# A change to a kernel

A Trainium2 kernel in raw Bass. Each change is traced through the code before it is run; then its result is given, and at the end why.

## The inputs

From the reference program:

~~~python
D_MODEL = 1024
BATCH = 1
SEQ = 256
DEPTH = 1
GLA_HEADS = 4
GLA_DK = 128
GLA_DV = 256
GLA_RANK = 16
GLA_TAU = 16.0
GLA_CHUNK = 64
MOBA_HEADS = 8
MOBA_DH = 64
MOBA_BLOCK = 256
MOBA_TOPK = 3
MOBA_Q_CHUNK = 16
REL_BUCKETS = 32
REL_MAX_DIST = 128
D_FF = 2816
CONV_W = 3
EPS = 1e-6
N_BRANCHES = 2
NEG_INF = -1e30
GLA_QK_W = GLA_HEADS * GLA_DK
GLA_V_W = GLA_HEADS * GLA_DV
MOBA_W = MOBA_HEADS * MOBA_DH
IN_SPLITS = (GLA_QK_W, GLA_QK_W, GLA_V_W, GLA_V_W, GLA_RANK, MOBA_W, MOBA_W, MOBA_W, N_BRANCHES * D_MODEL)
D_IN = 2 * GLA_QK_W + 2 * GLA_V_W + GLA_RANK + 3 * MOBA_W + N_BRANCHES * D_MODEL
D_MIX = D_MODEL
SB_HEADS = 8
SB_HEAD_DIM = 64
SB_WIDTH = SB_HEADS * SB_HEAD_DIM
POOL_WINDOWS = (2, 4, 8, 16)
POOL_GROUPS = len(POOL_WINDOWS)
POOL_WIDTH = D_MIX - SB_WIDTH
POOL_GROUP_DIM = POOL_WIDTH // POOL_GROUPS
IN_PROJ_COLS = 3 * SB_WIDTH + POOL_WIDTH
Q_BLOCK = 128
N_MEM = 256
MEM_HEADS = 4
MEM_HEAD_DIM = D_MODEL // MEM_HEADS
N_EXPERTS = 32
TOP_K = 4
def setup_inputs(seed=0):
    out = dict(first_inputs(seed))
    for name, value in second_inputs(seed + 1).items():
        if name != "x":
            out[name + "_2"] = value
    for name, value in third_inputs(seed + 2).items():
        if name != "x":
            out[name + "_3"] = value
    return out
def setup_inputs(seed=0):
    import zlib
    import numpy as np
    out = dict(_drawn_inputs(seed))
    spreads = {}
    factors = {'g_mem_q_2': 3.033,
     'b_expert_in_2': 5.637,
     'b_expert_out_2': 5.234,
     'l0_ffn1_norm_3': 3.948,
     'l0_a_q_norm_3': 8.0,
     'l0_a_k_norm_3': 8.0,
     'l0_idx_k_norm_3': 4.017,
     'l0_b_q_norm_3': 6.838,
     'l0_b_k_norm_3': 7.09,
     'l0_b_lq1_3': 3.402,
     'l0_b_lk1_3': 4.471,
     'l0_b_subln_3': 5.632,
     'l0_mem_norm_3': 8.0,
     'l0_mem_src_norm_3': 8.0,
     'l0_mem_q_norm_3': 8.0,
     'l0_mem_k_norm_3': 8.0,
     'l0_ffn2_norm_3': 7.668,
     'l1_ffn1_norm_3': 8.0,
     'l1_mix_norm_3': 8.0,
     'l1_c_q_norm_3': 8.0,
     'l1_c_k_norm_3': 8.0,
     'l1_c_rel_bias_3': 2.872,
     'l1_mem_norm_3': 8.0,
     'l1_mem_src_norm_3': 8.0,
     'l1_mem_q_norm_3': 8.0,
     'l1_mem_k_norm_3': 8.0,
     'l1_ffn2_norm_3': 28.255}
    for name, (base, spread) in spreads.items():
        noise = np.random.default_rng([zlib.crc32(name.encode()), seed]).standard_normal(out[name].shape)
        drawn = base * np.exp(spread * noise) if base else spread * noise
        out[name] = jnp.asarray(drawn.astype(out[name].dtype))
    for name, factor in factors.items():
        out[name] = (out[name] * factor).astype(out[name].dtype)
    return out
~~~

## The kernel

This version passes the check below. Parts that the changes do not touch are left out, as marked.

~~~python
import math
from contextlib import ExitStack
import numpy as np
import concourse.bass as bass
from concourse import mybir
F32 = mybir.dt.float32
ALU = mybir.AluOpType
ACT = mybir.ActivationFunctionType
AX_X = mybir.AxisListType.X
P = 128
T = 256
D = 1024
KT = D // P
CH = 4096
SLOTS = 5
# ... lines 16 to 18 left out
E = 32
LOT = 64
TOP = 4
MORE_LOTS = T * TOP // LOT
LAST_PAIR = E // 2 - 1
TAB = 512
MIX_HEADS, T5_HEADS, BAND_HEADS = 8, 12, 16
def layout(parts):
    at, out = 0, {}
# ... lines 28 to 167 left out
        self.filled, self.emptied = filled, emptied
# ... lines 169 to 178 left out
    def wait_filled(self, eng, key):
        bank, n = self.of[key]
        eng.wait_ge(self.filled[bank], n + 1)
        return bank
# ... lines 183 to 185 left out
def build(nc, stream, small_d, const_d, onehot_d, x_d, mem2_d, mem3_d, b_down_d, tables_d, out_d):
    n_chunks = stream.shape[0]
    with ExitStack() as ctx:
        def sb(name, cols, parts=P):
            return ctx.enter_context(nc.sbuf_tensor(f"sb_{name}", [parts, cols], F32))
        W = [sb(f"weights{s}", CH) for s in range(SLOTS)]
        X, H, SQ = sb("x", KT * T), sb("h", KT * T), sb("squares", KT * T)
        Q, K, O, R = sb("q", KT * T), sb("k", KT * T), sb("o", KT * T), sb("r", KT * T)
        V = sb("v", 3072)
        A = sb("a", 8192)
        EX, TR = sb("ex", 1024), sb("tr", 1024)
        RSTD, RSTD_X, BOTH_GAINS = sb("rstd", T + 2), sb("rstd_x", T), sb("both_gains", 18)
        ST, SM, REV = sb("stats", 64), sb("softmax_stats", 32), sb("reversal", P)
        NUMS = ctx.enter_context(nc.sbuf_tensor("sb_numbers", [P, 1 + MORE_LOTS], mybir.dt.int32))
        small, const = sb("small", N_SMALL), sb("const", N_CONST)
        PS = [ctx.enter_context(nc.psum_tensor(f"ps{b}", [P, 512], F32)) for b in range(8)]
        sems = {}
        def sem(name):
            if name not in sems:
# ... lines 205 to 211 stand in the diff
            return small[:, lo + a:hi if b is None else lo + b]
        def C(name, a=0, b=None):
            lo, hi = CONST[name]
            return const[:, lo + a:hi if b is None else lo + b]
# ... lines 216 to 219 left out
        ident, ones, block64 = C("ident"), C("ones"), C("block64")
        eps6, eps5, eps6_8, eps6_m, eps_both = (C("eps", i, i + 1) for i in range(5))
        FACTOR, TOKEN_FACTOR = RSTD[:, 0:T], [RSTD[:, T + t:T + t + 1] for t in range(2)]
        SOURCE2 = A[:, 22 * T:30 * T]
# ... lines 224 to 230 stand in the diff
            return dict(name=name, src=src, n=KT, group=KT, mat=ones, inv=1.0 / D, eps=eps, gain=gain, dst=dst)
        def gain_of(name, each=True):
            return lambda i: S(name, i if each else 0, (i if each else 0) + 1)
        NORMS, norm_number, squares_number = {}, {}, {}
# ... lines 235 to 246 left out
        def squares_free(eng, name):
            if name in LATE:
                eng.wait_ge(sem("squares_summed"), LATE[name] + 1)
            elif NORMS[name]["dst"] is None:
# ... lines 251 to 254 left out
        norm(dict(name="n_gla", src=O, n=8, group=2, mat=ones, inv=1 / 256, eps=eps6, gain=gain_of("gla_out"), dst=O))
        late(full("n_ffn", X, gain_of("norm_ffn"), H))
        late(dict(full("n_memkv2", SOURCE2, gain_of("g_mem_kv"), SOURCE2, eps5), factors=RSTD_X))
        late(dict(full("n_mem3", O, None, None), factors=RSTD_M))
        late(dict(full("n_mix2", X, lambda i: BOTH_GAINS[:, i:i + 1], H, eps_both),
                  first=dict(name="n_final", gain=gain_of("norm_final"), eps=eps6, then=1e-5)))
        norm(dict(name="n_sb", src=O, n=4, group=4, mat=ones, inv=1 / 512, eps=eps5, gain=gain_of("g_sb"), dst=O))
        norm(dict(name="n_pool", src=O[:, 4 * T:], n=4, group=4, mat=ones, inv=1 / 512, eps=eps5,
                  gain=gain_of("g_pool"), dst=O[:, 4 * T:]))
# ... lines 264 to 305 left out
        for l in ("l0", "l1"):
            ATT[f"{l}_mem"] = dict(heads=4, dh=128, bias=None,
                                   q=lambda h, t: [Q[:, h * T + t * P:h * T + t * P + P]], k=lambda h: [tile(R, h)],
                                   v=lambda h, s: V[:, 2048 + s * 512 + 128 * h:2048 + s * 512 + 128 * h + 128],
                                   factor=True,
                                   out=lambda h: tile(O, h))
        def ex(h):
            return (EX if h % 4 < 2 else SQ[:, 1024:2048])[:, (h % 2) * 512:(h % 2) * 512 + 512]
        def keys(causal, t):
            return slice(t * T, t * T + (P if causal and t == 0 else T))
        def tr(h):
            return TR[:, (h % 2) * 512:(h % 2) * 512 + 512]
        def stat(kind, h):
            c = {"max": 0, "nmax": 8, "sum": 16, "rec": 24}[kind] + 2 * (h % 4)
            return SM[:, c:c + 2]
        GLA = dict(EP=A[:, 4096:5120], EN=A[:, 5120:6144], KE=A[:, 6144:7168], KTOK=A[:, 7168:8192],
                   LOGA=SQ[:, 0:1024], T1=SQ[:, 1024:2048], ALR=O[0:33, 0:T], AT=TR[:, :])
        STATE = [None, R[:, 0:1024], R[:, 1024:2048], A[:, 5120:6144]]
        GATES = A[:, 4096:8192]
# ... lines 325 to 334 left out
        def stick(h, kind):
            at = (4 * (h % 2) + kind) * 512
            return A[:, at:at + STICK]
        POOLED, POOL_B = TR[:, 0:4 * T], EX[:, 0:4 * T]
        LOGIT, LOGIT_B, TOP4 = O[:, 0:72], [O[:, 900 + 40 * t:936 + 40 * t] for t in range(2)], O[:, 80:96]
        TOP_OF = [ST[:, 32 + 8 * t:40 + 8 * t] for t in range(2)]
        GATE_TOK, GATE_EXP, CHOSEN, PLACE = O[:, 160:224], O[:, 224:288], O[:, 288:352], O[:, 352:416]
        ROUTER_BIAS = O[:, 420:420 + E]
        TOP8, ZERO, IDX_W = ST[:, 32:40], ST[:, 56:58], ST[:, 40:56]
        H_TOK = R
        PAIR = 2 * LOT
        UPS = Q
        XG, HID = K[:, 0:KT * PAIR], K[:, KT * PAIR:2 * KT * PAIR]
        UPS_T = [V[:, 1024 * i:1024 * i + 512] for i in range(2)]
        SIG_T = [V[:, 1024 * i + 512:1024 * i + 768] for i in range(2)]
# ... lines 350 to 356 stand in the diff
        TURNED = [(2, 1), (0, 1), (3, 2), (0, 2)]
        RESULT = [(2, 2), (1, 2)]
        GATES_TURNED = (0, 3)
        class Lots:
            def __init__(self, tag, filled, emptied, base, loaded, loaded_base, freed):
                self.tag, self.filled, self.emptied, self.base = tag, filled, emptied, base
                self.loaded, self.loaded_base, self.freed = loaded, loaded_base, freed
            def sem(self, name):
                return sem(f"{self.tag}_{name}")
            def fill(self, i, bank, k):
                return i * PAIR_FILLS[bank] + (self.base[bank] + k)
            def wait_filled(self, eng, i, fill):
# ... lines 369 to 378 stand in the diff
            return 4 * (pair // 2) + pair % 2 + 2 * j
        SCORE, LEFT, LAM = A[:, 6144:6656], A[:, 6656:7168], R[:, 5 * T:5 * T + 128]
        COMBINED = [(Q[:, 0:1024], Q[:, 1024:2048], K[:, 0:1024]), (K[:, 1024:2048], O[:, 0:1024], O[:, 1024:2048])]
        TOKEN_SUMS, KEPT = [V[:, i * 512:(i + 1) * 512] for i in range(4)], [V[:, (8 + i) * T:(9 + i) * T] for i in range(4)]
        PROJECTED = [("q", 1), ("k", 0), ("k", 1), ("v", 0), ("v", 1)]
        FOUR_SPARE = [O[:, 0:1024], O[:, 1024:2048], V[:, 2048:3072], EX[:, :]]
        SUMS_AT = {"l0": A[:, 6144:8192], "l1": R[:, 0:2048]}
        PROJECT_KEPT = [TR[:, i * T:(i + 1) * T] for i in range(4)]
# ... lines 387 to 395 left out
        PARTIAL = [V[:, 2048:2560], V[:, 2560:3072]]
        block = ctx.enter_context(nc.Block())
        @block.tensor
        def _(pe):
# ... lines 400 to 405 left out
            def mm(out, lhsT, rhs, start, stop, skip=False):
                ins = pe.matmul(out, lhsT, rhs, start=start, stop=stop, skip_group_check=skip)
                if pending[0]:
                    pending[0] = 0
                    ins.then_inc(released, 1)
                    return None
                return ins
            def next_chunk():
                c = chunk[0]
                chunk[0] += 1
                moe_end = MOE_FIRST + MOE_CHUNKS * E
                if c < MOE_FIRST:
                    slot, nth = c % SLOTS, c // SLOTS
                else:
                    slot = (c - moe_end) % SLOTS
# ... lines 421 to 423 left out
                else:
                    pe.wait_ge(loaded[slot], 16 * (nth + 1))
# ... lines 426 to 433 left out
            def fm(name, src, chunks, pairs=False, norm=None, between={}):
                for c in range(chunks):
                    w = next_chunk()
                    for u in range(2):
                        b = ring_bank((name, 2 * c + u))
                        for m in range(2):
                            col = m * 256 + u * P if pairs else (2 * u + m) * P
                            for k in range(KT):
                                if norm and c == u == m == 0 and k % 2 == 0:
                                    norm_part(pe, norm, k // 2)
                                if name == "qa" and c == u == m == 0 and k == 4:
                                    pe.wait_ge(loaded[0], 16)
# ... lines 446 to 587 left out
            def softmax(name):
                a = ATT[name]
                n = a["heads"]
                for i in range(n + 3):
                    if i < n:
# ... lines 593 to 595 left out
                        for t in range(2 if biased else 0):
                            cols = keys(causal, t)
# ... lines 598 to 600 left out
                        for t in range(2):
                            qs, ks = a["q"](i, t), a["k"](i)
                            cols = keys(causal, t)
# ... lines 604 to 615 left out
            def softmax_pairs(name, fill=lambda p: None):
                a = ATT[name]
                n = a["heads"] // 2
                for p in range(n + 3):
                    if p < n:
                        bs = [ring_bank((name, "logits", 2 * p + e)) for e in range(2)]
                        for e in range(2):
                            for t in range(2):
                                cols = keys(True, t)
# ... lines 625 to 628 left out
                        for t in range(2):
                            cols = keys(True, t)
# ... lines 631 to 710 left out
            def project_seven(l, i):
# ... lines 712 to 722 left out
                def raw(k_half, n_half):
                    at = lambda k: (4 * k_half + k) * 512 + n_half * T
# ... lines 725 to 727 left out
                def tokens(t_half, k_half):
                    at = lambda k: (4 * k_half + k) * T + t_half * P
# ... lines 730 to 757 left out
            def down_seven(name, ready):
                for c, tiles_ in enumerate(DOWN_TILES):
# ... lines 760 to 766 left out
                    def raw(k_half, n_half):
                        at = lambda k, m: (k_half * half_n + k) * D + n_half * 512 + m * P
# ... lines 769 to 771 left out
                    def tokens(t_half, k_half):
                        at = lambda k: (tiles_[0] + k_half * half_n + k) * T + t_half * P
# ... lines 774 to 804 left out
            def memory(l, qn, q_chunks):
# ... lines 806 to 839 left out
                def onward(ks):
# ... lines 841 to 850 left out
                    for k, m in order:
                        ins = mm(PS[4 + m // 2][:, (m % 2) * T:(m % 2 + 1) * T],
                                 w[:, (k % 4) * D + m * P:(k % 4) * D + (m + 1) * P], O_tiles[k],
# ... lines 854 to 880 left out
                else:
# ... lines 882 to 890 left out
                    result(1)
                    onward([1])
                    turned(3)
# ... lines 894 to 900 stand in the diff
                oh = A[:, 0:3 * TAB]
                b = ring_bank("tab0")
                mm(PS[b][0:MIX_HEADS, :], S("tab_mix")[0:33, :], oh[0:33, 0:TAB], True, True).then_inc(banks.filled[b], 1)
# ... lines 904 to 1085 left out
            for t in range(2):
                ins = pe.transpose(PS[b][0:E, t * P:(t + 1) * P], GATE_TOK[:, t * E:(t + 1) * E], ident)
            ins.then_inc(banks.filled[b], 1)
            banks.wait_emptied(pe, "gates_turned")
# ... lines 1090 to 1096 stand in the diff
            def spread(last=False):
                for m in range(KT):
                    ins = pe.matmul(PS[4 + m // 2][:, (m % 2) * T:(m % 2 + 1) * T], Y_TOK[:, m * P:(m + 1) * P],
# ... lines 1100 to 1116 stand in the diff
                    for q in range(4):
                        ins = pe.transpose(ps[:, q * PAIR:(q + 1) * PAIR], UPS[:, c * 512 + q * P:c * 512 + (q + 1) * P], ident)
                    ins.then_inc(L.filled[TURNED[c][0]], 1)
                pe.wait_ge(L.sem("picked"), i + 1)
                for g, fill in enumerate(GATHERED):
                    ps = begin(fill)
                    for q in range(4):
                        for t in range(2):
                            d = 4 * g + q
                            ins = pe.matmul(ps[:, q * PAIR:(q + 1) * PAIR], H_TOK[:, t * D + d * P:t * D + (d + 1) * P],
                                            PICK[:, t * PAIR:(t + 1) * PAIR], start=t == 0, stop=t == 1)
                    ins.then_inc(L.filled[fill[0]], 1)
                begin(MULTIPLIED[0])
                begin(MULTIPLIED[1])
                for fill in GATHERED:
                    L.wait_emptied(pe, i, fill)
                own = [slice(e * LOT, (e + 1) * LOT) for e in range(2)]
                freed = [0]
                def release(ins):
                    freed[0] += 1
                    ins.then_inc(L.freed, 1)
                for c in range(4):
                    w = [weights(), weights()]
                    ps = begin(MULTIPLIED[c])
# ... lines 1141 to 1147 stand in the diff
                                release(ins)
                    ins.then_inc(L.filled[MULTIPLIED[c][0]], 1)
                    if c:
                        turn(c - 1)
# ... lines 1152 to 1154 left out
                for c in range(2):
                    w = [weights(), weights()]
                    if c == 0:
                        pe.wait_ge(L.sem("hidden"), i * 4 + 2)
                    for k in range(4 * c, 4 * c + 4):
                        if k == 4:
                            pe.wait_ge(L.sem("hidden"), i * 4 + 3)
                        if k == 6:
                            pe.wait_ge(L.sem("hidden"), i * 4 + 4)
# ... lines 1164 to 1170 stand in the diff
                                if k == 4 * c + 3 and n == 1 and e == 0:
                                    release(ins)
                                if k == KT - 1 and e == 1:
                                    ins.then_inc(L.filled[RESULT[n][0]], 1)
                    if c == 0:
                        turn(3)
                pe.wait_ge(L.sem("picked_gates"), i + 1)
# ... lines 1178 to 1180 left out
                    if t == 0:
                        release(ins)
                ins.then_inc(L.filled[GATES_TURNED[0]], 1)
                assert freed[0] == 2 * MOE_CHUNKS
# ... lines 1185 to 1192 stand in the diff
                for t in range(2):
                    ins = pe.matmul(PS[0][0:E, 0:2], CHOSEN[:, t * E:(t + 1) * E], ones[:, 0:2], start=t == 0, stop=t == 1)
                ins.then_inc(sem("more_sums"), 1)
                pe.wait_ge(sem("more_steps"), 1)
                pe.matmul(PS[0][0:E, 0:2], C("strict")[0:E, 0:E], MORE[:, 8:10], start=True, stop=True
                          ).then_inc(sem("more_sums"), 1)
                pe.wait_ge(sem("more_steps"), 2)
                pe.matmul(PS[0][:, 0:MORE_LOTS], ones[0:E, :], MORE_E, start=True, stop=True)
                pe.matmul(PS[0][:, MORE_LOTS:2 * MORE_LOTS], ones[0:E, :], MORE_W, start=True, stop=True
                          ).then_inc(sem("more_sums"), 1)
# ... lines 1203 to 1212 stand in the diff
            results_copied(first_lots, E // 2)
            spread(last=True)
            ring[0] = 0
            for l in ("l0", "l1"):
# ... lines 1217 to 1226 left out
                if l == "l0":
# ... lines 1228 to 1243 left out
                    for t in range(2):
                        for hp in range(0, 4, 2):
                            bs = [banks.begin(pe, ("idx", t, hp + m), 4 + hp + m) for m in range(2)]
                            for j in range(2):
                                for m, b in enumerate(bs):
# ... lines 1249 to 1296 left out
                down(f"{l}_w_out", tiles(O, 8), {1: lambda: pe.wait_ge(sem("subln_scaled"), 1)} if l == "l0" else {},
# ... lines 1298 to 1301 left out
        def _(act):
# ... lines 1303 to 1327 left out
            def squares_only(name, ready):
# ... lines 1329 to 1332 left out
                for part in range(norm_parts(name)):
                    ready(act, part)
                    cols = slice(2 * part * T, min(2 * part + 2, n["n"]) * T)
                    if "first" in n:
                        for i in (2 * part, 2 * part + 1):
                            act.activation(tile(SQ, i), tile(n["src"], i), ACT.Square, scale=n["first"]["gain"](i))
                        act.activation(R[:, cols], n["src"][:, cols], ACT.Square).then_inc(sem("norm_squares"), 1)
                    else:
                        act.activation(SQ[:, cols], n["src"][:, cols], ACT.Square).then_inc(sem("norm_squares"), 1)
# ... lines 1342 to 1359 left out
            def late_root(name):
                n = NORMS[name]
                b = banks.wait_filled(act, (name, 0))
                cols = slice(T if name == "n_moe" else 0, T if name == "n_memkv2" else T + 2)
# ... lines 1364 to 1372 left out
            def exps(slot, b, causal, factor=None):
                for t in range(2):
                    cols = keys(causal, t)
# ... lines 1376 to 1551 left out
            for j in range(FT):
                if j in (3, 9):
                    name = {3: "n_memkv2", 9: "n_mem3"}[j]
                    squares_only(name, lambda eng, part: eng.wait_ge(sem(f"{name}_loaded"), 16))
# ... lines 1556 to 1618 left out
            def pair(i, L):
                def copy_of(fill, dst, cols=512):
                    L.wait_filled(act, i, fill)
                    act.activation(dst, PS[fill[0]][:, 0:cols], ACT.Copy).then_inc(L.emptied[fill[0]], 1)
                def sigmoid(c):
                    act.wait_ge(L.sem("gate"), i * 4 + (c + 1))
                    act.activation(SIG_T[c % 2], UPS_T[c % 2][:, 0:256], ACT.Sigmoid, scale=1.702).then_inc(L.sem("sigmoid"), 1)
                for g, fill in enumerate(GATHERED):
                    copy_of(fill, XG[:, g * 512:(g + 1) * 512])
                for c in range(4):
                    copy_of(MULTIPLIED[c], UPS[:, c * 512:(c + 1) * 512])
                    if c:
                        sigmoid(c - 1)
                sigmoid(3)
                for n in range(2):
                    copy_of(RESULT[n], Y_TOK[:, n * 512:(n + 1) * 512])
                copy_of(GATES_TURNED, SPREAD, cols=T)
            with act.Fori(0, LAST_PAIR) as i:
                pair(i, first_lots)
            with act.If(act.value_load(NUMS[0:1, 0:1]) > LOT):
                act.wait_ge(sem("more_listed"), 1)
                for b in range(4):
                    act.sem_inc(more_lots.emptied[b], 1)
# ... lines 1642 to 1703 left out
        def _(dve):
# ... lines 1705 to 1735 left out
            def late_norm(name, x_part, meanwhile=lambda: None):
# ... lines 1737 to 1760 left out
                cols = slice(T if name == "n_moe" else 0, T + 2)
                dve.reciprocal(RSTD[:, cols], RSTD[:, cols]).then_inc(sem("factors"), 1)
# ... lines 1763 to 1850 left out
            def sum_tokens(sums_=TOKEN_SUMS):
                part = lambda t, k: H[:, :].rearrange("p (k t) -> p k t", t=T)[:, 4 * k:4 * k + 4, t * P:(t + 1) * P]
                s1, s2, s3, s4 = [s.rearrange("p (k t) -> p k t", t=P) for s in sums_]
                done = sem("tokens_summed")
                for dst, a, b, op in ((s1, part(1, 0), part(1, 1), ALU.add), (s2, s1, part(0, 0), ALU.subtract),
                                      (s3, part(0, 0), part(1, 0), ALU.subtract), (s4, part(0, 1), s2, ALU.subtract)):
                    token_steps[0] += 1
                    dve.tensor_tensor(dst, a, b, op).then_inc(done, 1)
                    dve.wait_ge(done, token_steps[0])
            def combine(name, c):
                slot, nth = seven_at[name, c]
                dve.wait_ge(loaded[slot], 16 * (nth + 1))
# ... lines 1863 to 1865 left out
            def combine_parts(part, t1, t2, t4, g):
                done = sem("combined")
                dve.tensor_tensor(t1, part(0, 1), part(0, 0), ALU.subtract).then_inc(done, 1)
                dve.tensor_tensor(part(0, 1), part(1, 1), part(0, 1), ALU.subtract).then_inc(done, 1)
                dve.wait_ge(done, 4 * g + 1)
                dve.tensor_tensor(t2, part(1, 1), t1, ALU.subtract).then_inc(done, 1)
                dve.wait_ge(done, 4 * g + 3)
                dve.tensor_tensor(t4, part(1, 0), t2, ALU.subtract).then_inc(done, 1)
            def project_combine(l, i):
                part, c = PROJECTED[i]
                slot, nth = seven_at[f"{l}_{part}", c]
                dve.wait_ge(loaded[slot], 16 * (nth + 1))
                quarter = lambda k, n: W[slot][:, :].rearrange("p (k n) -> p k n", n=512)[:, 4 * k:4 * k + 4, n * T:(n + 1) * T]
                t1, t2, t4 = [t.rearrange("p (k n) -> p k n", n=T) for t in project_buffers(i)]
                done, g, n = sem("combined"), seven_number[f"{l}_{part}", c], combined_number[f"{l}_{part}", c]
                dve.tensor_tensor(t1, quarter(0, 1), quarter(0, 0), ALU.subtract).then_inc(done, 1)
                dve.tensor_tensor(quarter(0, 1), quarter(1, 1), quarter(0, 1), ALU.subtract).then_inc(done, 1)
                dve.wait_ge(done, 4 * n + 1)
                if i:
                    dve.wait_ge(sem("products"), 3 * g - 1)
                dve.tensor_tensor(t2, quarter(1, 1), t1, ALU.subtract).then_inc(done, 1)
                dve.wait_ge(done, 4 * n + 3)
                if i:
                    dve.wait_ge(sem("products"), 3 * g)
                dve.tensor_tensor(t4, quarter(1, 0), t2, ALU.subtract).then_inc(done, 1)
            def project_out(l, i):
# ... lines 1892 to 1895 left out
                def out(role, kept, t, n):
                    b, _ = banks.of[name, role, c]
                    if part == "v":
                        at = t * 1024 + c * 512 + n * T
# ... lines 1900 to 1919 left out
            def down_sums(name, c, acts):
                tiles_ = DOWN_TILES[c]
                half_n = len(tiles_) // 2
                slot, nth = seven_at[name, c]
                dve.wait_ge(loaded[slot], 16 * (nth + 1))
# ... lines 1925 to 1932 left out
                done = sem("acts_summed")
                for dst, a, b, op in ((s1, part(1, 0), part(1, 1), ALU.add), (s2, s1, part(0, 0), ALU.subtract),
                                      (s3, part(0, 0), part(1, 0), ALU.subtract), (s4, part(0, 1), s2, ALU.subtract)):
                    act_steps[0] += 1
                    dve.tensor_tensor(dst, a, b, op).then_inc(done, 1)
                    dve.wait_ge(done, act_steps[0])
# ... lines 1939 to 2069 left out
            at = GLA["AT"].rearrange("p (n i) -> p n i", i=P)
# ... lines 2071 to 2099 left out
            dve.tensor_tensor(O[:, :], O[:, :], R[:, :], ALU.mult).then_inc(sem("gla_out"), 1)
# ... lines 2101 to 2173 left out
            for i in range(8 + 2):
                if i < 8:
# ... lines 2176 to 2180 left out
                    sp = stick(i, 2)
                    link(dve.scalar_tensor_tensor(out=sp, in0=PS[b][:, 0:STICK], scalar=0.0, in1=t1, op0=ALU.max, op1=ALU.add))
                    dve.tensor_tensor(ls, sp, C("strict"), ALU.mult).then_inc(sem("sb_stay"), 1)
                    dve.tensor_tensor(t1, PS[b][:, 0:STICK], sp, ALU.subtract).then_inc(banks.emptied[b], 1)
# ... lines 2185 to 2253 left out
            dve.tensor_copy(NUMS[:, 0:1], ST[:, 30:31]).then_inc(sem("counted"), 1)
            dve.wait_ge(sem("counted"), 1)
            def pick(i, L, e, place):
                for t in range(2):
                    for s in range(2):
                        at = t * PAIR + s * LOT
                        ins = dve.tensor_scalar(PICK[:, at:at + LOT], C("number"), place(s, t), None, ALU.is_equal)
                ins.then_inc(L.sem("picked"), 1)
                dve.wait_ge(L.filled[GATES_TURNED[0]], L.fill(i, GATES_TURNED[0], 0))
                for t in range(2):
                    for s in range(2):
                        at = t * PAIR + s * LOT
                        ins = dve.tensor_scalar(PICK_G[:, at:at + LOT], C("number"), place(s, t),
                                                GATE_TOK[:, bass.ds(e(s) + t * E, 1)], ALU.is_equal, ALU.mult)
                ins.then_inc(L.sem("picked_gates"), 1)
            def hidden(i, L, e):
                for c in range(4):
                    L.wait_filled(dve, i, TURNED[c])
# ... lines 2272 to 2278 left out
                    ins.then_inc(L.emptied[TURNED[c][0]], 1)
                    L.wait_emptied(dve, i, TURNED[c])
                    dve.tensor_scalar(g, g, 7.0, None, ALU.min).then_inc(L.sem("gate"), 1)
                    dve.tensor_scalar(u, u, 7.0, -7.0, ALU.min, ALU.max).then_inc(L.sem("up"), 1)
                    dve.wait_ge(L.sem("up"), i * 4 + (c + 1))
                    dve.scalar_tensor_tensor(out=u, in0=u, scalar=1.0, in1=g, op0=ALU.add, op1=ALU.mult
                                             ).then_inc(L.sem("gate_up"), 1)
                    dve.wait_ge(L.sem("gate_up"), i * 4 + (c + 1))
                    dve.wait_ge(L.sem("sigmoid"), i * 4 + (c + 1))
                    dve.tensor_tensor(HID[:, c * 256:(c + 1) * 256], u, SIG_T[c % 2], ALU.mult
                                      ).then_inc(L.sem("hidden"), 1)
            def first_lots_pair(i):
                expert = lambda s: i * 2 + s
# ... lines 2292 to 2295 left out
            with dve.If(dve.value_load(NUMS[0:1, 0:1]) > LOT):
# ... lines 2297 to 2322 left out
                dve.tensor_copy(NUMS[:, 1:1 + MORE_LOTS], PS[0][:, 0:MORE_LOTS]).then_inc(sem("more_listed"), 1)
                dve.wait_ge(sem("more_listed"), 1)
                dve.wait_ge(more_lots.filled[GATES_TURNED[0]], 1)
                with dve.Fori(0, MORE_LOTS // 2) as i:
                    lot_experts = [dve.value_load(NUMS[0:1, bass.ds(i * 2 + (1 + s), 1)], min_val=0, max_val=E - 1)
                                   for s in range(2)]
                    expert = lambda s: lot_experts[s]
# ... lines 2330 to 2337 left out
                more_lots.wait_filled(dve, MORE_LOTS // 2 - 1, GATES_TURNED)
            first_lots_pair(LAST_PAIR)
            x_part = x_added_part("moe")
            for l in ("l0", "l1"):
# ... lines 2342 to 2355 left out
                dve.wait_ge(sem(f"bias{nb}_loaded"), 32)
# ... lines 2357 to 2381 left out
                if l == "l0":
# ... lines 2383 to 2408 left out
                    for i in range(4 + 1):
# ... lines 2410 to 2428 left out
                        for m in range(2 if i < 4 else 0):
                            b = banks.wait_filled(dve, ("diff", "logits", i, m))
                            slot = 2 * i + m
# ... lines 2432 to 2436 left out
                    for t in range(2):
                        cols = keys(True, t)
                        ins = dve.tensor_tensor(LEFT[:, cols], LEFT[:, cols], SCORE[:, cols], ALU.not_equal)
                    link(ins)
                    for t in range(2):
                        cols = keys(True, t)
                        dve.tensor_scalar(ATT["dsa"]["mask"][:, cols], LEFT[:, cols], -1.0, -NEG, ALU.add, ALU.mult
# ... lines 2444 to 2447 left out
                    dve.tensor_scalar(O[:, 4 * T:], O[:, 4 * T:], 1.0 - LAMBDA_INIT, None, ALU.mult).then_inc(sem("subln_scaled"), 1)
# ... lines 2449 to 2457 left out
        def _(sp):
            def load(c, slot, dst):
                sp.dma_start(dst, stream[c]).then_inc(loaded[slot], 16)
            sp.dma_start(small[:, 0:ALL_GAINS], small_d[:, 0:ALL_GAINS]).then_inc(sem("gains_loaded"), 16)
            sp.dma_start(X[:, 0:4 * T], x_d[:, 0:4 * T]).then_inc(sem("x_loaded"), 16)
            sp.dma_start(W[0][:, 0:CH // 2], stream[0][:, 0:CH // 2]).then_inc(sem("first_half_loaded"), 16)
            sp.dma_start(X[:, 4 * T:], x_d[:, 4 * T:]).then_inc(sem("x_rest_loaded"), 16)
            sp.dma_start(W[0][:, CH // 2:], stream[0][:, CH // 2:]).then_inc(loaded[0], 16)
            sp.dma_start(const[:, :], const_d).then_inc(sem("const_loaded"), 16)
            sp.dma_start(small[:, ALL_GAINS:], small_d[:, ALL_GAINS:]).then_inc(sem("small_loaded"), 16)
            for c in range(1, SLOTS):
                load(c, c, W[c][:, :])
            whole = MOE_FIRST // SLOTS
            with sp.Fori(1, whole) as i:
                for s in range(SLOTS):
                    sp.wait_ge(released, i * SLOTS + (s + 1 - SLOTS))
                    load(i * SLOTS + s, s, W[s][:, :])
# ... lines 2475 to 2516 stand in the diff
                for s in range(SLOTS):
                    sp.wait_ge(released, i * SLOTS + (tail + s + 1 - SLOTS))
                    load(i * SLOTS + (tail + s), s, W[s][:, :])
            for c in range(tail + whole * SLOTS, n_chunks):
                sp.wait_ge(released, c - SLOTS + 1)
                load(c, (c - tail) % SLOTS, W[(c - tail) % SLOTS][:, :])
        @block.gpsimd
        def _(pool):
            pool.wait_ge(sem("x_rest_loaded"), 16)
            pool.dma_start(REV[:, :], onehot_d[:, 2 * TAB:2 * TAB + P]).then_inc(sem("onehot_loaded"), 16)
            pool.dma_start(A[:, 0:3 * TAB], onehot_d).then_inc(sem("onehot_loaded"), 16)
            for i, (n, src) in enumerate(((MIX_HEADS, EX[0:MIX_HEADS, 0:512]), (T5_HEADS, EX[0:T5_HEADS, 512:1024]),
                                          (BAND_HEADS, TR[0:BAND_HEADS, 0:512]))):
# ... lines 2530 to 2532 left out
            def load_bias(i, n, ready):
                ready()
                dst = A[:, 0:n * 512].rearrange("p (h q k) -> p h q k", h=n, q=2)
                for t in range(2):
                    src = bass.AP(tensor=tables_d.tensor, offset=i * 16 * TAB + P - P * t, ap=[[1, P], [TAB, n], [1, T]])
                    pool.dma_start(dst[:, :, t, :], src).then_inc(sem(f"bias{i}_loaded"), 16)
            def store():
                for part in (0, 2):
                    x_part_added(pool, "l1_ffn2_down", part)
                    cols = slice(part * 2 * T, (part + 2) * 2 * T)
                    pool.dma_start(out_d[:, cols], X[:, cols]).then_inc(sem("stored"), 16)
# ... lines 2544 to 2548 left out
            pool.dma_start(O[:, :], mem3_d).then_inc(sem("n_mem3_loaded"), 16)
# ... lines 2550 to 2580 left out
~~~

## The check

Each version is built for the chip and then run in the instruction-level simulator with its race detector on. The run must end, and the outputs must be finite and agree with the reference within bounds. A version can fail by a data race, a semaphore race, a deadlock, NaN or inf, wrong values, a read of memory that it has not written, or a refusal by the build. The simulator fills memory that was never written with NaN and refuses most reads of bytes that still belong to an earlier tile.

## Change 1, to the kernel above

~~~diff
--- before.py
+++ after.py
@@ -205,7 +205,7 @@
                 sems[name] = ctx.enter_context(nc.semaphore(name))
             return sems[name]
         banks = Banks([sem(f"bank{b}_filled") for b in range(8)], [sem(f"bank{b}_emptied") for b in range(8)])
-        loaded = [sem(f"slot{s}_loaded") for s in range(SLOTS + 1)]
+        loaded = [sem(f"slot{s}_loaded") for s in range(SLOTS + 3)]
         released = sem("chunks_released")
         def S(name, a=0, b=None):
             lo, hi = SMALL[name]
@@ -224,7 +224,9 @@
         RSTD_M = S("w_alr", 0, T + 2)
         FACTOR_M, TOKEN_FACTOR_M = RSTD_M[:, 0:T], [RSTD_M[:, T + t:T + t + 1] for t in range(2)]
         RQ, NEG_RQ = ST[:, 0:8], ST[:, 8:16]
-        moe_slots = W + [A[:, 0:CH]]
+        moe_slots = [[w[:, :]] for w in W] + [[A[:, 0:CH]], [A[:, CH:2 * CH]],
+                                              [EX[:, :], TR[:, :], V[:, 2048:3072], O[:, 1024:2048]]]
+        MOE_SLOTS = len(moe_slots)
         MOE_FIRST = 35 + 14
         MOE_CHUNKS = 6
         def full(name, src, gain, dst, eps=eps6):
@@ -350,7 +352,7 @@
         Y_TOK, SPREAD = SQ[:, D:2 * D], SQ[:, 4 * PAIR:4 * PAIR + T]
         PICK, PICK_G = SQ[:, 0:2 * PAIR], SQ[:, 2 * PAIR:4 * PAIR]
         PAIR_CHUNKS = [(s, c) for c in range(MOE_CHUNKS) for s in range(2)]
-        moe_order = [(MOE_FIRST + j) % SLOTS for j in range(SLOTS)] + [SLOTS]
+        moe_order = [(MOE_FIRST + j) % SLOTS for j in range(SLOTS)] + list(range(SLOTS, MOE_SLOTS))
         PAIR_FILLS = [4, 3, 3, 3]
         GATHERED = [(3, 0), (2, 0)]
         MULTIPLIED = [(0, 0), (1, 0), (3, 1), (1, 1)]
@@ -369,10 +371,10 @@
                 eng.wait_ge(self.filled[fill[0]], self.fill(i, *fill) + 1)
             def wait_emptied(self, eng, i, fill):
                 eng.wait_ge(self.emptied[fill[0]], self.fill(i, *fill) + 1)
-        first_lots = Lots("expert", banks.filled, banks.emptied, [0] * 4, loaded, [0] * (SLOTS + 1), released)
+        first_lots = Lots("expert", banks.filled, banks.emptied, [0] * 4, loaded, [0] * MOE_SLOTS, released)
         more_lots = Lots("more", [sem(f"more_bank{b}_filled") for b in range(4)],
                          [sem(f"more_bank{b}_emptied") for b in range(4)], [1] * 4,
-                         [sem(f"more_slot{i}_loaded") for i in range(SLOTS + 1)], [0] * (SLOTS + 1), sem("more_chunks_released"))
+                         [sem(f"more_slot{i}_loaded") for i in range(MOE_SLOTS)], [0] * MOE_SLOTS, sem("more_chunks_released"))
         MORE, MORE_OFF, MORE_POS = O[0:E, 416:448], O[:, 448:464], O[:, 464:468]
         MORE_OH, MORE_W, MORE_E = O[0:E, 768:816], O[0:E, 816:832], O[0:E, 832:848]
         def index_head(pair, j):
@@ -894,7 +896,8 @@
                     result(2)
                     result(3)
                     onward([2, 3])
-            loads_before_tail = [sum(1 for c in range(MOE_FIRST) if c % SLOTS == s) + E for s in range(SLOTS)]
+            loads_before_tail = [sum(1 for c in range(MOE_FIRST) if c % SLOTS == s) + MOE_CHUNKS * E // MOE_SLOTS
+                                 for s in range(SLOTS)]
             def bias_tables():
                 pe.wait_ge(sem("small_loaded"), 16)
                 pe.wait_ge(sem("onehot_loaded"), 32)
@@ -1090,7 +1093,7 @@
             pe.wait_ge(sem("b_down_loaded"), 16)
             assert chunk[0] == MOE_FIRST and not pending[0]
             first_lots.base[:] = banks.fills[0:4]
-            first_lots.loaded_base[:] = [sum(1 for c in range(MOE_FIRST) if c % SLOTS == s) for s in range(SLOTS)] + [0]
+            first_lots.loaded_base[:] = [sum(1 for c in range(MOE_FIRST) if c % SLOTS == s) for s in range(SLOTS)] + [0] * (MOE_SLOTS - SLOTS)
             for t in range(2):
                 for u in range(2):
                     banks.wait_emptied(pe, ("h_tok", t, u))
@@ -1100,17 +1103,20 @@
                                     SPREAD, start=False, stop=last, skip_group_check=True)
                     if last and m % 2:
                         ins.then_inc(banks.filled[4 + m // 2], 1)
-            def pair(i, L):
+            def pair(d, p, L):
+                i = d * 2 + p
                 used = [0]
                 def begin(fill):
                     pe.wait_ge(L.emptied[fill[0]], L.fill(i, *fill))
                     return PS[fill[0]]
                 def weights():
-                    n = used[0]
+                    n = 2 * MOE_CHUNKS * p + used[0]
                     used[0] += 1
-                    slot = moe_order[n % MOE_CHUNKS]
-                    pe.wait_ge(L.loaded[slot], (i * 2 + (n // MOE_CHUNKS + L.loaded_base[slot] + 1)) * 16)
-                    return moe_slots[slot]
+                    slot = moe_order[n % MOE_SLOTS]
+                    parts = moe_slots[slot]
+                    pe.wait_ge(L.loaded[slot], (d * 3 + (n // MOE_SLOTS + L.loaded_base[slot] + 1)) * (16 * len(parts)))
+                    width = CH // len(parts)
+                    return lambda at, cols: parts[at // width][:, at % width:at % width + cols]
                 def turn(c):
                     L.wait_emptied(pe, i, MULTIPLIED[c])
                     ps = begin(TURNED[c])
@@ -1141,7 +1147,7 @@
                     for k in range(KT):
                         for e in range(2):
                             ins = pe.matmul(ps[own[e], :], XG[:, k * PAIR + e * LOT:k * PAIR + (e + 1) * LOT],
-                                            w[e][:, k * 512:(k + 1) * 512], start=k == 0, stop=k == KT - 1)
+                                            w[e](k * 512, 512), start=k == 0, stop=k == KT - 1)
                             if k == 0 and e == 0 and c:
                                 release(ins)
                             if k == KT - 1 and e == 0:
@@ -1164,7 +1170,7 @@
                         for n in range(2):
                             for e in range(2):
                                 ins = pe.matmul(ps[n][own[e], :], HID[:, k * PAIR + e * LOT:k * PAIR + (e + 1) * LOT],
-                                                w[e][:, (k % 4) * D + n * 512:(k % 4) * D + (n + 1) * 512],
+                                                w[e]((k % 4) * D + n * 512, 512),
                                                 start=k == 0, stop=k == KT - 1, skip_group_check=True)
                                 if k == 4 * c and n == 0 and e == 0:
                                     release(ins)
@@ -1185,8 +1191,10 @@
             def results_copied(L, n):
                 for b in range(4):
                     pe.wait_ge(L.emptied[b], n * PAIR_FILLS[b] + L.base[b])
-            with pe.Fori(0, LAST_PAIR) as i:
-                pair(i, first_lots)
+            with pe.Fori(0, LAST_PAIR // 2) as d:
+                pair(d, 0, first_lots)
+                pair(d, 1, first_lots)
+            pair(LAST_PAIR // 2, 0, first_lots)
             results_copied(first_lots, LAST_PAIR)
             pe.wait_ge(sem("counted"), 1)
             with pe.If(pe.value_load(NUMS[0:1, 0:1]) > LOT):
@@ -1203,10 +1211,11 @@
                 pe.wait_ge(sem("more_listed"), 1)
                 for b in range(4):
                     pe.sem_inc(more_lots.filled[b], 1)
-                with pe.Fori(0, MORE_LOTS // 2) as i:
-                    pair(i, more_lots)
+                with pe.Fori(0, MORE_LOTS // 4) as d:
+                    pair(d, 0, more_lots)
+                    pair(d, 1, more_lots)
                 results_copied(more_lots, MORE_LOTS // 2)
-            pair(LAST_PAIR, first_lots)
+            pair(LAST_PAIR // 2, 1, first_lots)
             for b in range(4):
                 banks.skip(b, PAIR_FILLS[b] * (E // 2))
             chunk[0] += MOE_CHUNKS * E
@@ -2475,42 +2484,51 @@
             for c in range(whole * SLOTS, MOE_FIRST):
                 sp.wait_ge(released, c - SLOTS + 1)
                 load(c, c % SLOTS, W[c % SLOTS][:, :])
-            at = lambda n: MOE_FIRST + PAIR_CHUNKS[n][0] * MOE_CHUNKS + PAIR_CHUNKS[n][1]
-            for n in range(2 * MOE_CHUNKS):
-                slot = moe_order[n % MOE_CHUNKS]
+            at = lambda n: MOE_FIRST + n // (2 * MOE_CHUNKS) * (2 * MOE_CHUNKS) + (
+                PAIR_CHUNKS[n % (2 * MOE_CHUNKS)][0] * MOE_CHUNKS + PAIR_CHUNKS[n % (2 * MOE_CHUNKS)][1])
+            def load_parts(c, slot, done):
+                width = CH // len(moe_slots[slot])
+                for j, part in enumerate(moe_slots[slot]):
+                    sp.dma_start(part, stream[c][:, j * width:(j + 1) * width]).then_inc(done, 16)
+            def load_pair(d, p):
+                for n in range(2 * MOE_CHUNKS * p, 2 * MOE_CHUNKS * (p + 1)):
+                    slot = moe_order[n % MOE_SLOTS]
+                    sp.wait_ge(released, d * (4 * MOE_CHUNKS) + (MOE_FIRST + n + 1 - MOE_SLOTS))
+                    load_parts(d * (4 * MOE_CHUNKS) + at(n), slot, loaded[slot])
+            for n in range(4 * MOE_CHUNKS):
+                slot = moe_order[n % MOE_SLOTS]
                 if n < SLOTS:
                     sp.wait_ge(released, MOE_FIRST + n - SLOTS + 1)
                 elif n == SLOTS:
                     x_added(sp, "w_out2")
-                else:
-                    sp.wait_ge(released, MOE_FIRST + n - MOE_CHUNKS + 1)
-                load(at(n), slot, moe_slots[slot][:, :])
-            def load_pair(i):
-                for n in range(2 * MOE_CHUNKS):
-                    slot = moe_order[n % MOE_CHUNKS]
-                    sp.wait_ge(released, i * (2 * MOE_CHUNKS) + (MOE_FIRST + n + 1 - MOE_CHUNKS))
-                    load(i * (2 * MOE_CHUNKS) + at(n), slot, moe_slots[slot][:, :])
-            with sp.Fori(1, LAST_PAIR) as i:
-                load_pair(i)
+                elif n == SLOTS + 2:
+                    banks.wait_filled(sp, ("mem2_o", 3))
+                elif n >= MOE_SLOTS:
+                    sp.wait_ge(released, MOE_FIRST + n - MOE_SLOTS + 1)
+                load_parts(at(n), slot, loaded[slot])
+            with sp.Fori(1, LAST_PAIR // 2) as d:
+                load_pair(d, 0)
+                load_pair(d, 1)
+            load_pair(LAST_PAIR // 2, 0)
             tail = MOE_FIRST + MOE_CHUNKS * E
             sp.wait_ge(sem("counted"), 1)
             with sp.If(sp.value_load(NUMS[0:1, 0:1]) > LOT):
                 sp.wait_ge(sem("more_listed"), 1)
                 sp.wait_ge(released, tail - 2 * MOE_CHUNKS)
                 sp.sem_inc(more_lots.freed, MOE_CHUNKS)
-                with sp.Fori(0, MORE_LOTS // 2) as i:
-                    lot_experts = [sp.value_load(NUMS[0:1, bass.ds(i * 2 + (1 + s), 1)], min_val=0, max_val=E - 1)
-                                   for s in range(2)]
-                    for n, (s, c) in enumerate(PAIR_CHUNKS):
-                        slot = moe_order[n % MOE_CHUNKS]
-                        sp.wait_ge(more_lots.freed, i * (2 * MOE_CHUNKS) + (n + 1))
-                        sp.dma_start(moe_slots[slot][:, :], stream[lot_experts[s] * MOE_CHUNKS + (MOE_FIRST + c)]
-                                     ).then_inc(more_lots.loaded[slot], 16)
+                with sp.Fori(0, MORE_LOTS // 4) as d:
+                    for p in range(2):
+                        lot_experts = [sp.value_load(NUMS[0:1, bass.ds(d * 4 + (2 * p + 1 + s), 1)], min_val=0, max_val=E - 1)
+                                       for s in range(2)]
+                        for n, (s, c) in enumerate(PAIR_CHUNKS, 2 * MOE_CHUNKS * p):
+                            slot = moe_order[n % MOE_SLOTS]
+                            sp.wait_ge(more_lots.freed, d * (4 * MOE_CHUNKS) + (n + 1))
+                            load_parts(lot_experts[s] * MOE_CHUNKS + (MOE_FIRST + c), slot, more_lots.loaded[slot])
                 sp.wait_ge(more_lots.freed, MOE_CHUNKS * (MORE_LOTS + 1))
-            load_pair(LAST_PAIR)
+            load_pair(LAST_PAIR // 2, 1)
             for s in range(SLOTS):
                 j = moe_order.index(s)
-                sp.wait_ge(released, tail - MOE_CHUNKS + j + 1)
+                sp.wait_ge(released, tail - MOE_SLOTS + j + 1)
                 load(tail + s, s, W[s][:, :])
             whole = (n_chunks - tail) // SLOTS
             with sp.Fori(1, whole) as i:
~~~

### Trace

1. Hunks in order.
   - `loaded` grows from 6 to 8 semaphores.
   - `moe_slots` becomes lists of parts: five W tiles, A[0:4096], A[4096:8192], and the quartet EX, TR, V[2048:3072], O[1024:2048].
   - `moe_order` has 8 entries; `more_slot` semaphores become 8.
   - `loads_before_tail` adds 192//8 instead of 32; `loaded_base` is padded with three zeros.
   - PE `pair` takes (d, p), and `weights()` returns a lambda. Both expert matmuls call the lambda.
   - PE loops run double pairs.
   - SP loads 24 chunks per d in parts, with a new `mem2_o` wait; the overflow loop and tail waits are rewritten.

2. Shapes. For the quartet, `width = CH // len(parts)` = 1024. EX and TR have 1024 columns, V has 3072, O has KT*T = 2048, so every part is [128, 1024]. PE asks for `w[e](k * 512, 512)`: at % 1024 is 0 or 512, so the run ends by 1024. The down call asks for (k%4)*1024 + n*512, with the same residues. At k=7 gating, at=3584 gives part 3, offset 512. No read crosses a part. All operands are fp32 SBUF, legal for the moving side.

3. Chunk order. `moe_order` = [4,0,1,2,3,5,6,7]. SP's `at(n)` for n=12 is 49+12+0, and for n=13 is 49+12+6: the second pair's experts, chunk 0. PE's p=1 starts at n = 12 and takes two at a time, matching PAIR_CHUNKS. Both sides use n % 8, so the slots agree.

4. Loaded counts. Before the experts, slots 0 to 3 hold 10 loads (49 chunks), slot 4 holds 9. PE at d=0, n=0 waits slot 4 for (0+0+9+1)*16 = 160: the tenth load. At n=8 it waits 176. At d=1, n=0 it waits (3+0+10)*16 = 208, the 13th load, after three per d. For the quartet at n=7 it waits 1*64, and four DMAs add 16 each. Could 64 be met early by another fill? The next fill (n=15) needs `released` ≥ 49+15-7 = 57, that is, chunk 7 released by matmuls that ran after the 64 wait. The Trainium skill's DMA page warns about two in-flight DMAs sharing a semaphore; here the wait is for their full sum, so no partial sum passes.

5. Released counts. Chunk n reuses the place of n-8, free when `released` ≥ 49+(n-8)+1 = 49+n-7. The code has `MOE_FIRST + n - MOE_SLOTS + 1`, equal. In `load_pair`, 24d is added. Last: d=7, n=23 waits 49+168+16 = 233, chunk 183 released. PE releases per pair: c=0 one, c=1..3 two each, down four, `if t == 0` one: 12, as the assert demands. Each second chunk of a pair is released on the next in-order matmul group. The tensor-engine page states that matmuls finish in program order, so the count means what SP assumes.

6. Loop bounds. PE runs d 0..6 (pairs 0..13), then pair(7,0)=14, then after the If pair(7,1)=15. `results_copied(first_lots, LAST_PAIR)` expects 15. SP preloads d=0, runs d=1..6, `load_pair(7,0)`, the If, then `load_pair(7,1)`. ACT and DVE still loop i=0..14 and then 15, and fills use i = 2d+p, so the bank counts match.

7. Overflow branch. SP seeds `more_lots.freed` with 6 though there are 8 slots. Chunk n waits n+1, so it loads after n-5 releases where n-7 would do: conservative. Does it stall? n=6 needs one release; PE needs only chunks 0 and 1 to give it. End wait 6*17 = 102 = 6+96. Four d iterations of 24 make 96 chunks. The expert index 4d+2p+1+s equals 2i+1+s. Main loading stops at chunk 179, and `released` ≥ tail-12 precedes the first overflow load, so all slots are empty. The next main load follows the 102 wait. This closes.

8. Tail. 192 = 24*8, so the last eight chunks sit in order positions 0..7. `tail - MOE_SLOTS + j + 1` frees exactly chunk tail-8+j. `loads_before_tail` = 10+24 or 9+24, the true counts.

9. First fill of A[4096:8192] at n==6 has no wait of its own. Who used it? SOURCE2 = A[5632:7680], read by the memory key and value projections. At n=4 SP already waited `released` ≥ 49, and n=5 and 6 are behind it on the issuing sequencer. All 49 earlier chunks have then been consumed, and with them the matmuls reading SOURCE2. `stick` ends by column 4096 provided STICK, in a line left out, is at most 512. This closes for the printed users.

10. First fill of the quartet at n==7 waits `banks.wait_filled(sp, ("mem2_o", 3))`. The PE block is traced earlier, so the key can exist. The call that would use this name is left out. That fill follows the attention's reads of EX, TR, V and O by PE.

11. Later users of the quartet during the experts. Router names stay in O below 976: LOGIT_B ends at 940+36, MORE_E at 848. UPS_T and SIG_T end at V[1792]. Y_TOK, PICK and SPREAD are in SQ, XG and HID in K, UPS in Q, H_TOK in R. None meets the quartet or upper A. Where `b_down` lives stands in lines left out, so nothing printed settles that; no collision can be shown.

12. After the experts, `load_bias` writes A[0:n*512]; its `ready` is unseen. Formerly A[0:4096] held the very last chunk (n%6==5), so a correct release-based guard already needed `tail`; the new occupants end at tail-3, tail-2 and tail-1. The same guard covers them. Any mem3 reload during the experts is unseen too.

13. Operand forms. `stream[c][:, a:b]` slices a row chosen by a loop value; `bass.ds` indices with loop values are already used elsewhere. Four more semaphores are added; the total cannot be formed from the printed lines.

14. Weighing. Counts, slots, parts and loop splits all agree for first, middle and last trips. The riskiest new access is the quartet's first DMA, closed by the `mem2_o` wait together with `released` ≥ 49. The residual doubt is an unseen tenant of EX, TR, V[2048:], O[1024:] or upper A, which would show as a data race. The forecast is a pass.

Verdict before the run: it passes the check (chance of passing: 71 in 100).

### Result

The version deadlocked.

~~~text
DeadlockException: Deadlock detected!
simulate(): machine quiescent with 7 timeline(s) still parked — deadlock:
  Core 0: PE waits for SP, SP waits for PE.
  The program has branches, so an instruction said to be still to come may never run.
  Core 0: PE is stuck at I-2509 (EventSemaphore, just before kernel.py:1149): slot4_loaded (Sem120) is 160 and must be >= 496. SP I-16129 (DMACopy, kernel.py:2492) would add 16, but SP is stuck at it; 9 more instructions would add to it.
  Core 0: SP is stuck at I-16129 (DMACopy, kernel.py:2492): chunks_released (Sem124) is 49 and must be >= 50. PE I-2524 (Matmult, kernel.py:1149) would add 1, but comes 15 instructions after I-2509, where PE is stuck; 140 more instructions would add to it.
  Core 0: DVE is stuck at I-17012 (FusedRegOps, just before kernel.py:2286): bank2_filled (Sem102) is 35 and must be >= 36. PE I-2496 (Matmult, kernel.py:1132) adds 1 on each pass of its loop, and PE is stuck in that loop at I-2509; 65 more instructions would add to it.
  Core 0: PL is stuck at I-16957 (DMACopy, kernel.py:2556): bank1_filled (Sem101) is 34 and must be >= 89. PE I-2552 (Matmult, kernel.py:1149) would add 1, but comes 41 instructions after I-2509, where PE is stuck; 65 more instructions would add to it.
  Core 0: ACT is stuck at I-10383 (Activation, kernel.py:1631): bank0_filled (Sem100) is 33 and must be >= 34. PE I-2525 (Matmult, kernel.py:1149) would add 1, but comes 16 instructions after I-2509, where PE is stuck; 65 more instructions would add to it.
~~~

## Trying a fix

PE waits for `slot4_loaded` >= 496 although 160 is right for its first trip: the wait is `(d * 3 + (0 + 9 + 1)) * 16`, and 496 is that value at d = 7. The gather loop assigns `d = 4 * g + q`, which ends as 7 at g = 1, q = 3. `d` is now also `pair`'s parameter, and `weights()` reads it only after the gather; `i` was formed earlier and stays right. The changed line `def pair(d, p, L):` set this off. SP, having loaded eight chunks, needs `chunks_released` 50 and sees 49; DVE, ACT and PL wait behind PE. A repair must keep the trip value until `weights()` runs. Renaming the gather index does so at the collision. No other printed line of `pair` rebinds `d` or `p`.

~~~diff
--- before.py
+++ after.py
@@ -1129,6 +1129,6 @@
                     for q in range(4):
                         for t in range(2):
-                            d = 4 * g + q
-                            ins = pe.matmul(ps[:, q * PAIR:(q + 1) * PAIR], H_TOK[:, t * D + d * P:t * D + (d + 1) * P],
+                            h_tile = 4 * g + q
+                            ins = pe.matmul(ps[:, q * PAIR:(q + 1) * PAIR], H_TOK[:, t * D + h_tile * P:t * D + (h_tile + 1) * P],
                                             PICK[:, t * PAIR:(t + 1) * PAIR], start=t == 0, stop=t == 1)
                     ins.then_inc(L.filled[fill[0]], 1)
~~~

With `d` intact, the first wait is 160, already reached; PE then releases chunk 49 and SP gets its 50. Later waits rise by three loads per `d`, as SP supplies them. The rename keeps the same columns of `H_TOK` and adds no count or space. The risk is a second fault behind the deadlock: a user of the quartet or of A[4096:8192] in left-out lines, or the first fills there. PL's wait for 89 on `bank1_filled` suggests the later bias load is guarded, so a pass is likelier. Chance of passing: 77 in 100.

The patched version passed the check.

The run confirms that the rebinding caused the deadlock and that no second fault lies behind it in the check; the patched version was not run on a chip. The patch cures the fault and gives up nothing: the waits and the slots stay as the change meant them. The overflow calls run through the same `pair`, so they are mended too, though nothing printed shows that this run entered that branch.

## Why change 1 failed

The rule is Python's closure scoping, visible in the code: a nested function reads a variable of its enclosing function as it stands at the call, so an assignment in that function rebinds its parameter for the closure too. In the earlier kernel `pair(i, L)` shared no name with the gather loop, and its `weights()` read `i`.

The wrong threshold is in the program itself, so a chip should hang too (not run).

The trace in hindsight. Step 4 went wrong: "PE at d=0, n=0 waits slot 4 for (0+0+9+1)\*16 = 160". It assumed that `d` inside `weights()` still held the loop index when called. The printed `d = 4 * g + q`, an unchanged line in the body of `pair`, runs before `w = [weights(), weights()]`. The later figure of 208 for d=1 is wrong for the same reason; that wait too would be 496. The 176 at n=8 becomes 512, and the quartet's "1\*64" becomes 22\*64 = 1408. In the patched version the step's own figures hold.

Step 7 took PE's overflow waits as sound, though they pass through the same closure. Step 14's "Counts, slots, parts and loop splits all agree" therefore fails for PE's load waits. Steps 2, 3, 5 and 8, on the part widths, the chunk order, the release counts and the tail counts, recount correctly.

To carry over. When a change renames or adds a parameter or a local variable of a function, or makes a nested function read another one, search the unchanged body for assignments to that name, and evaluate nested functions with the value the name holds where they are called.
